# A change to a kernel

A Trainium2 kernel in raw Bass. Each change is traced through the code before it is run; then its result is given, and at the end why.

## The inputs

From the reference program:

~~~python
D_MODEL = 1024
BATCH = 1
SEQ = 256
DEPTH = 2
N_A_LAYERS = DEPTH // 2
N_B_LAYERS = DEPTH - N_A_LAYERS
D_FF = 2816
FFN_HALF = 0.5
EPS = 1e-6
MEM_TOKENS = 256
MEM_HEADS = 4
MEM_HEAD_DIM = 64
MEM_WIDTH = MEM_HEADS * MEM_HEAD_DIM
MIX_WIDTH = D_MODEL - MEM_WIDTH
CONV_CH = MIX_WIDTH
CONV_WIDTH = 3
MLA_HEADS = 6
QK_NOPE_DIM = 128
QK_ROPE_DIM = 64
QK_HEAD_DIM = QK_NOPE_DIM + QK_ROPE_DIM
V_HEAD_DIM = 128
Q_LORA_RANK = 384
KV_LORA_RANK = 256
ROPE_THETA = 10000.0
Q_BLOCK = 128
MEM_LEN = 256
D_RG = 1024
RG_BLOCKS = 4
RG_BLOCK = D_RG // RG_BLOCKS
RG_C = 8.0
CONV_W = 4
D_ML = 1024
ML_HEADS = 4
ML_HEAD_DIM = D_ML // ML_HEADS
ML_CHUNK = 128
D_XA = 1024
XA_HEADS = 4
XA_HEAD_DIM = D_XA // XA_HEADS
N_BRANCH = 3
N_IN = 2 * D_RG + 2 * D_ML + 2 * ML_HEADS + D_XA + N_BRANCH * D_MODEL
D_FF_2 = 3584
N_EXPERTS = 8
TOP_K = 2
MOE_BLOCK = 128
N_DENSE = (DEPTH + 1) // 2
N_MOE = DEPTH // 2
_drawn_inputs = setup_inputs
def setup_inputs(seed=0):
    out = dict(first_inputs(seed))
    for name, value in second_inputs(seed + 1).items():
        if name != "x":
            out[name + "_2"] = value
    return out
def setup_inputs(seed=0):
    import zlib
    import numpy as np
    out = dict(_drawn_inputs(seed))
    spreads = {}
    factors = {'mem_norm_g': 8.0,
     'g_mem_q': 8.0,
     'g_mem_k': 8.0,
     'g_q_lora': 8.0,
     'g_q_nope': 8.0,
     'g_q_rope': 8.0,
     'kv_norm_g': 6.234,
     'g_ckv': 7.4,
     'g_k_nope': 8.0,
     'g_k_rope': 8.0,
     'conv_rg_b_2': 182.032,
     'rg_b_a_2': 200.0,
     'rg_b_x_2': 200.0,
     'conv_ml_b_2': 11.475,
     'ml_b_i_2': 64.0,
     'ml_norm_g_2': 23.34,
     'mem_norm_g_2': 8.0,
     'b_merge_2': 3.699,
     'router_b_2': 39.36,
     'conv_rg_w_2': 22.352,
     'rg_w_a_2': 64.0,
     'rg_w_x_2': 64.0,
     'rg_lambda_2': 64.0,
     'norm_ffn_g_2': 8.0,
     'w_br_rg_2': 8.0}
    for name, (base, spread) in spreads.items():
        noise = np.random.default_rng([zlib.crc32(name.encode()), seed]).standard_normal(out[name].shape)
        drawn = base * np.exp(spread * noise) if base else spread * noise
        out[name] = jnp.asarray(drawn.astype(out[name].dtype))
    for name, factor in factors.items():
        out[name] = (out[name] * factor).astype(out[name].dtype)
    return out
~~~

## The kernel

This version passes the check below. Parts that the changes do not touch are left out, as marked.

~~~python
from contextlib import ExitStack
import numpy as np
import concourse.bass as bass
from concourse import mybir
F32 = mybir.dt.float32
F32R = mybir.dt.float32r
I32 = mybir.dt.int32
ACT = mybir.ActivationFunctionType
ALU = mybir.AluOpType
AXX = mybir.AxisListType.X
PARTS = 128
TOK = 256
TT = TOK // PARTS
D = 1024
KT = D // PARTS
# ... lines 16 to 24 left out
HEADS, HD = 4, 256
EXPERTS = 8
SLOTS = 128
CHUNK = 512
NCHUNK = D_FF2 // CHUNK
UNIT = 16 * PARTS
BODY = 6
RING = 3
HALVES = 3
HALF = UNIT // 2
NEG = -1e30
TWO_PI = 2.0 * np.pi
def unit_plan():
# ... lines 38 to 49 left out
    total = sum(n for _, n in plan)
# ... lines 51 to 56 left out
PLAN, START, DENSE_UNITS = unit_plan()
# ... lines 58 to 103 left out
EXPERT_UNITS = 6 * NCHUNK
def param_plan():
    cols = [("norm_g", 6 * KT), ("mem_norm_g", 2 * KT), ("g_mem_q", 2), ("g_mem_k", 2), ("conv_w", 3 * CT),
# ... lines 107 to 110 left out
            ("b_merge", 2 * 3 * KT), ("norm_ffn_g", 2 * KT), ("final_g", KT), ("w_if", 2 * KT * 2 * HEADS),
            ("b_if", 4), ("router_w", KT * EXPERTS), ("router_b", EXPERTS)]
# ... lines 113 to 115 left out
        at += n
    return out, at
PARAM, PARAM_COLS = param_plan()
# ... lines 119 to 125 stand in the diff
        at += n
    return out, at
CONST, CONST_COLS = const_plan()
def constants():
    c = np.zeros((PARTS, CONST_COLS), np.float32)
    def put(name, a):
        at, n = CONST[name]
        c[:, at:at + n] = a.reshape(PARTS, n)
    p = np.arange(PARTS)
    put("ident", np.eye(PARTS))
# ... lines 136 to 144 left out
    put("before", (p[:, None] < p[None, :]).astype(np.float32))
    put("slot", np.broadcast_to(p[None, :].astype(np.float32), (PARTS, PARTS)))
    own = p[:, None] + PARTS * np.arange(TT)[None, :]
    other = np.arange(TOK)
    put("causal", np.where(other[None, None, :] <= own[:, :, None], 0.0, NEG))
    put("causal_t", np.where(other[None, None, :] >= own[:, :, None], 0.0, NEG))
    pick = np.zeros((PARTS, HEADS, TOK), np.float32)
    for h in range(HEADS):
        pick[h, h, :] = 1.0
# ... lines 154 to 159 stand in the diff
        self[name] = self.get(name, 0) + n
        return self[name]
    def now(self, name):
        return self.get(name, 0)
def two_blocks(nc, stream, experts, params, consts, positions, x_in, mem1, mem2, out):
    mem2_in = mem2
    ctx = ExitStack()
    with ctx:
        def sb(name, shape, dt=F32):
            return ctx.enter_context(nc.sbuf_tensor(name, shape, dt))
        def sem(name):
            return ctx.enter_context(nc.semaphore(name))
        ring = sb("ring", [PARTS, RING, UNIT])
# ... lines 173 to 185 left out
        par = sb("par", [PARTS, PARAM_COLS])
        con = sb("con", [PARTS, CONST_COLS])
        rs = sb("rs", [PARTS, 6 * TOK])
        sg = sb("sg", [PARTS, 2, 512])
        hid = sb("hid", [PARTS, 2, 512])
        at_s, at_p = hid[:, 0, :], hid[:, 1, :]
        at_t = sb("at_t", [PARTS, 512])
        small = sb("small", [PARTS, 6])
        lamt = sb("lamt", [PARTS, 7, 2 * KT])
# ... lines 195 to 201 stand in the diff
        def padded(i, tiles, pad):
            return page_of[i][:, 0:tiles * (TOK + pad)].rearrange("p (k t) -> p k t", k=tiles)
        def P(name, i=0, n=1):
            at = PARAM[name][0] + i
            return par[:, at:at + n]
        def C(name, i=0, n=None):
            at, size = CONST[name]
            return con[:, at + i:at + i + (size if n is None else n)]
        X, H, SQ = page(0), page(1), page(2)
        ones = C("ones", 0, PARTS)
        pick = C("pick").rearrange("p (h t) -> p h t", h=HEADS)
        unit_full = [sem(f"unit_full{i}") for i in range(RING)]
        unit_done = sem("unit_done")
        bank_read = [sem(f"bank_read{i}") for i in range(3)]
        first_done = sem("first_done")
        hi_ready = sem("hi_ready")
        lo_ready = sem("lo_ready")
        half_normed = sem("half_normed")
# ... lines 220 to 225 stand in the diff
        hid_step = sem("hid_step")
        quad_read = sem("quad_read")
        loaded = sem("loaded")
# ... lines 229 to 237 left out
        x_ready = sem("x_ready")
# ... lines 239 to 267 left out
        xt_done = sem("xt_done")
        xt_ready = sem("xt_ready")
# ... lines 270 to 272 left out
        sel_ready = sem("sel_ready")
# ... lines 274 to 283 left out
        moe_hi = sem("moe_hi")
        moe_lo = sem("moe_lo")
# ... lines 286 to 295 left out
        def wait(eng, s, value):
            if type(value) is int and value <= 0:
                return
            eng.wait_ge(s, value)
        class Steps:
            def __init__(self, eng, s):
                self.eng, self.s, self.n = eng, s, 0
            def did(self, ins):
                ins.then_inc(self.s, 1)
                self.n = self.n + 1
            def wait(self):
                wait(self.eng, self.s, self.n)
        def wait_read(eng, p):
            eng.wait_ge(bank_read[p % 3], p // 3 + 1)
# ... lines 310 to 312 left out
        def wait_last_read(eng, u0, b):
            p = max((p for p in range(SLOT[u0]) if p % 3 == b), default=-1)
            wait(eng, bank_read[b], p // 3 + 1)
        def ffn_unit(u0, i):
            return u0 if type(i) is int and i == 0 else u0 + 3 * i - 1
        def by_pairs(eng, n, peel, body):
            for i in range(peel):
                body(i, i % 2)
            pairs = (n - peel) // 2
            with eng.Fori(0, pairs) as r:
                for s in range(2):
                    body(2 * r + (peel + s), s)
            for i in range(peel + 2 * pairs, n):
                body(i, i % 2)
        def two(b):
            return b[:, :].rearrange("p (m t) -> p m t", m=2)
# ... lines 329 to 334 stand in the diff
        rs_x, rs_m, rs_xx = rs[:, 4 * TOK:5 * TOK], rs[:, 3 * TOK:4 * TOK], rs[:, 5 * TOK:6 * TOK]
        mem_k, mem_v, mem_q = page(10)[:, 4:6, :], page(10)[:, 6:8, :], page(11)[:, 6:8, :]
        Y_conv, Y_mla = page(5), page(7)
# ... lines 338 to 354 left out
        x2 = tokens(3, D)
# ... lines 356 to 361 left out
        w_hi = [expert_parts[:, i, 0:UNIT] for i in range(RING)]
        w_lo = [expert_parts[:, RING, 0:UNIT], expert_parts[:, RING + 1, 0:UNIT],
                half_lo[:, 0:2, :].rearrange("p h c -> p (h c)")]
        @block.sync
        def _(sp):
            sp.dma_start(X, x_in).then_inc(x_loaded, 16)
            sp.dma_start(con[:], consts).then_inc(loaded, 16)
            sp.dma_start(par[:], params).then_inc(loaded, 16)
            for s in range(RING):
                sp.dma_start(ring[:, s, :], stream[STREAM[s], :, :]).then_inc(unit_full[s], 16)
            sp.dma_start(mem_raw, mem1).then_inc(mem_in, 16)
            sp.dma_start(mem2, mem2_in).then_inc(mem_loaded, 16)
            def reload(u, r=0):
                if SPLIT[u - RING]:
                    sp.wait_ge(lo_ready, 2 * BODY * r + 2 * (RANK[u - RING] + 1))
                else:
                    sp.wait_ge(unit_done, BODY * r + (u - RING + 1))
                at = STREAM[u] if type(r) is int else bass.ds(BODY * r + STREAM[u], 1)
                sp.dma_start(ring[:, u % RING, :], stream[at, :, :]).then_inc(unit_full[u % RING], 16)
# ... lines 381 to 388 left out
            def expert_load(s, r, before=0):
                sp.wait_ge(moe_lo, 2 * BODY * r + 2 * (before + s - RING + 1))
                sp.dma_start(ring[:, s % RING, :], experts[s if type(r) is int else bass.ds(BODY * r + s, 1), :, :])\
                  .then_inc(unit_full[s % RING], 16)
            for s in range(RING):
                sp.wait_ge(unit_done, EU0 + s - RING + 1)
                sp.dma_start(ring[:, s, :], experts[s, :, :]).then_inc(unit_full[s], 16)
# ... lines 396 to 401 left out
            passes = sp.value_load(cnt[0:1, 0:1], min_val=EXPERTS, max_val=2 * EXPERTS)
# ... lines 403 to 407 left out
            sp.dma_start(out, H).then_inc(stored, 16)
            sp.wait_ge(stored, 16)
        @block.gpsimd
        def _(pool):
            pool.dma_start(angle[:, 0, :].bitcast(I32), positions).then_inc(pos_loaded, 16)
            def low(u, r=0):
                for s in range(2):
                    h = 2 * RANK[u] + s
                    pool.wait_ge(hi_ready, 2 * BODY * r + (h + 1))
                    nc.gpsimd.tensor_tensor(half_lo[:, h % HALVES, :], ring[:, u % RING, s * HALF:(s + 1) * HALF],
                                            half_hi[:, h % HALVES, :].bitcast(F32), ALU.subtract).then_inc(lo_ready, 1)
# ... lines 419 to 433 left out
        def _(pe):
            t = Tally()
            mm = nc.tensor.matmul
# ... lines 437 to 447 left out
            def split_columns(b, u, r=0, fresh=False):
                for m in range(2):
                    w_hi, w_lo = half(u, m, r)
# ... lines 451 to 457 left out
            def column_half(b, u, m):
                w_hi, w_lo = half(u, m)
# ... lines 460 to 464 left out
            def opening(first, second=None):
                n = t.add("entry", 1)
                parts = [first + (0,), first + (1,)] + ([second + (0,)] if second else [])
                for i, (b, u, m) in enumerate(parts):
                    w_hi, w_lo = half(u, m)
# ... lines 470 to 476 left out
                for i, (b, u, m) in enumerate(parts):
                    w_hi, w_lo = half(u, m)
# ... lines 479 to 645 left out
            def x_norm():
                stream_norm()
                wait_normed()
# ... lines 649 to 725 left out
            for l in range(2):
# ... lines 727 to 753 left out
                def block_diagonal(src, u):
                    w = unit(u)
                    pe.wait_ge(quad_read, t.now("quad"))
# ... lines 757 to 762 left out
                    last.then_inc(unit_done, 1)
                    t.add("quad", 1)
                pe.wait_ge(y_ready, t.now("y"))
                w = unit(U["wv"][0])
                pe.wait_ge(quad_read, t.now("quad"))
# ... lines 768 to 773 left out
                last.then_inc(unit_done, 1)
# ... lines 775 to 784 left out
                pe.wait_ge(quad_read, t.now("quad"))
                pe.wait_ge(rows_ready, l + 1)
                def ml_scores(h, n):
                    wait(pe, w_ready, n - 1)
# ... lines 789 to 798 left out
                def ml_sums(h, n):
                    wait(pe, so_ready, n - 1)
# ... lines 801 to 824 left out
                project(H, U["gr"])
                project(H, U["gm"])
                pe.wait_ge(y_ready, t.add("y", 1))
                project(rg_r, U["brr"])
                if l == 0:
                    norm(KT, KT, ones)
                pe.wait_ge(normed, ml_normed)
                project(ml_y, U["brm"])
                pe.wait_ge(merged_ready, l + 1)
# ... lines 834 to 857 stand in the diff
            mm(bank[7][:, 8:16], C("before"), chosen[:, 8:16], start=True, stop=False)
            mm(bank[7][:, 8:16], ones, chosen[:, 0:8], start=False, stop=True)
            mm(bank[7][:, 16:24], ones, chosen[:, 0:8], start=True, stop=False)
            mm(bank[7][:, 16:24], ones, chosen[:, 8:16], start=False, stop=True).then_inc(pos_done, 1)
            pe.wait_ge(cnt_ready, 1)
            passes = pe.value_load(cnt[0:1, 0:1], min_val=EXPERTS, max_val=2 * EXPERTS)
# ... lines 864 to 873 left out
                    last = nc.tensor.transpose(bank[7][:, m * PARTS:(m + 1) * PARTS], onehot[:, 2 + m, :], C("ident"))
# ... lines 875 to 887 left out
            with pe.Fori(0, passes) as n:
                def expert_half(u, s, c):
                    pe.wait_ge(moe_lo, 2 * EXPERT_UNITS * n + 24 * c + (2 * u + s + 1))
                    return w_hi[u % RING], w_lo[u % RING]
                def columns(u, b, c=0):
                    for k in range(KT):
                        if k % 2 == 0:
                            hi, lo = expert_half(u + k // 4, k // 2 % 2, c)
                        cols = slice((k % 4) * CHUNK, (k % 4 + 1) * CHUNK)
                        last = products(b[:, :], xs_hi[:, k, :], xs_lo[:, k, :], hi[:, cols], lo[:, cols], k == 0, k == KT - 1)
                        if k % 4 == 3:
                            last.then_inc(unit_done, 1)
# ... lines 900 to 905 left out
                def down(i, u, c=0):
                    pe.wait_ge(ht_ready, NCHUNK * n + 2 * c + (i + 1))
                    for k in range(4):
                        hi, lo = expert_half(u + k // 2, k % 2, c)
# ... lines 910 to 914 left out
                        if k % 2:
                            last.then_inc(unit_done, 1)
# ... lines 917 to 942 left out
        def _(act):
# ... lines 944 to 947 left out
            def roots(nk, gs, dim, dst=rs, at=0, guard=True):
# ... lines 949 to 951 left out
                for j in range(0, nk // gs, 2):
                    n = min(2, nk // gs - j)
                    act.wait_ge(ss_ready, t.add("rs", 1))
                    nc.scalar.activation(dst[:, (at + j) * TOK:(at + j + n) * TOK], bank[3][:, 0:n * TOK], ACT.Sqrt,
                                         bias=C("eps"), scale=1.0 / dim).then_inc(rs_ready, 1)
# ... lines 957 to 964 left out
            def hi(u, s, h, r=0):
# ... lines 966 to 1065 left out
            def x_norm():
                norm(X, KT, KT, D, stream=x_ready, before=4 * t.now("x") - 4)
# ... lines 1068 to 1070 left out
            def gain(name, i):
                return lambda k: P(name, i * KT + k)
# ... lines 1073 to 1136 left out
            def read_out(u, j, dst, func, bias=None):
                b, read = bank[SLOT[u[j]] % 3], bank_read[SLOT[u[j]] % 3]
                def work():
                    if bias is None:
                        last = nc.scalar.activation(dst[:, 2 * j:2 * j + 2, :], two(b), func)
                    else:
                        for s in range(2):
                            last = nc.scalar.activation(dst[:, 2 * j + s, :], b[:, s * TOK:(s + 1) * TOK], func,
                                                        bias=bias(2 * j + s))
# ... lines 1146 to 1178 left out
            for l in range(2):
# ... lines 1180 to 1215 left out
                def beside(h):
                    for j in ((1, 2), (3, 4), (5, 6), (7,))[h]:
                        gate_x(j)
                attention(HEADS, beside, lambda: gate_x(0))
                def quads(w_, copy):
                    act.wait_ge(unit_done, U[w_][0] + 1)
# ... lines 1222 to 1252 left out
                act.wait_ge(quad_read, t.now("quad"))
                for i in range(KT):
                    nc.scalar.activation(rg_a[:, i, :], rg_r[:, i, :], ACT.Exp, scale=lamt[:, 5, l * KT + i:l * KT + i + 1])
                for h in range(HEADS):
# ... lines 1257 to 1261 left out
                    if h == 1:
                        for i in range(KT):
                            last = nc.scalar.activation(rg_r[:, i, :], rg_r[:, i, :], ACT.Tanh,
                                                        scale=lamt[:, 6, l * KT + i:l * KT + i + 1])
                        steps.did(last)
                    if h == 2:
                        steps.wait()
                        nc.scalar.activation(rg_r[:, :, :], rg_r[:, :, :], ACT.Sqrt).then_inc(rg_ready, 1)
# ... lines 1270 to 1273 left out
                nc.scalar.activation(SQ[:, :, :], ml_h[:, :, :], ACT.Square).then_inc(sq_ready, 1)
                quads("wx", lambda: recurrent(rg_i, "b_x"))
                wait(act, normed, t.add("norm", 1) - 1)
                for j in (0, 2):
                    act.wait_ge(ss_ready, t.add("rs", 1))
                    nc.scalar.activation(rs[:, j * TOK:(j + 2) * TOK], bank[3][:, 0:2 * TOK], ACT.Sqrt,
                                         bias=C("eps"), scale=1.0 / HD).then_inc(rs_ready, 1)
# ... lines 1281 to 1284 left out
                for j in range(4):
                    read_out(U["gm"], j, gml, ACT.Sigmoid, lambda i: P("b_merge", (l * 3 + 1) * KT + i))
                for j in range(4):
                    done(U["brr"][j])
                if l == 0:
                    act.wait_ge(mem_loaded, 32)
                    norm(mem2, KT, KT, D)
                for j in range(4):
                    done(U["brm"][j])
                t.add("x", 1)
# ... lines 1295 to 1302 stand in the diff
                                            bias=rt[:, 4, m:m + 1])
# ... lines 1304 to 1316 stand in the diff
                        act.wait_ge(moe_hid, NCHUNK * n + 2 * c + (i - 1))
                    nc.scalar.activation(sg[:, i % 2, :], bank[2 * (i % 2)][:, :], ACT.Silu).then_inc(moe_sg, 1)
                def turned(i, c=0):
                    act.wait_ge(ht_done, NCHUNK * n + 2 * c + (i + 1))
# ... lines 1321 to 1342 stand in the diff
            t = Tally()
            v = nc.vector
            steps = Steps(dve, dve_step)
            def did(ins):
                steps.did(ins)
                steps.wait()
            def tick(s, n=1, at=0):
                v.memset(mark[:, at:at + 1], 0.0).then_inc(s, n)
            def norm(src, nk, gs, g, dst, signal=normed, split=False, r=rs, at=0):
# ... lines 1352 to 1362 left out
                if split:
                    n = t.add("split", 1)
                    for i in range(2):
                        dve.wait_ge(h_hi_ready, 2 * n - 1 + i)
                        v.tensor_tensor(h_lo[:, 4 * i:4 * i + 4, :], H[:, 4 * i:4 * i + 4, :],
                                               h_hi[:, 4 * i:4 * i + 4, :].bitcast(F32), ALU.subtract).then_inc(h_split, 1)
            def x_norm(name, i, split=True):
                norm(X, KT, KT, lambda k: P(name, i * KT + k), H, split=split)
            def both(a, n=2):
                return a.unsqueeze(1).broadcast_to([PARTS, n, TOK])
            def x_low(g, j):
                dve.wait_ge(xg_hi, 4 * t.now("entry") + j + 1)
# ... lines 1375 to 1385 left out
            def ffn(u0, nf, scale, beside=()):
                h0 = t.now("hid")
                pair = ffn_banks(u0)
                def hidden(i, odd):
                    dve.wait_ge(unit_done, ffn_unit(u0, i) + 1)
                    v.tensor_tensor(sg[:, odd, :].rearrange("p (m t) -> p m t", m=2), two(bank[pair[odd][0]]), both(rs_x),
                                    ALU.mult).then_inc(gate_scaled, 1)
                    dve.wait_ge(unit_done, ffn_unit(u0, i) + 2)
# ... lines 1394 to 1408 left out
                dve.wait_ge(unit_done, u0 + 3 * nf)
                for j in range(4):
                    v.scalar_tensor_tensor(X[:, 2 * j:2 * j + 2, :], two(bank[4 + j]), scale,
                                           X[:, 2 * j:2 * j + 2, :], ALU.mult, ALU.add).then_inc(x_ready, 1)
                t.add("x", 1)
            def attention(heads, scale, mask, put, early=None, between=None):
                def score(h):
                    n = t.add("score", 1)
                    dve.wait_ge(sc_done, n)
                    wait(dve, e_ready, n - 1)
# ... lines 1419 to 1428 left out
                for h in range(heads):
# ... lines 1430 to 1441 left out
                    put(h).then_inc(y_ready, 1)
            def read_out(u, j, dst, by=None):
                p = SLOT[u[j]]
                dve.wait_ge(unit_done, u[j] + 1)
                if by is None:
                    ins = v.tensor_copy(dst[:, 2 * j:2 * j + 2, :], two(bank[p % 3]))
# ... lines 1448 to 1462 stand in the diff
            def convolve(src, tiles, taps, w, b, dst):
                did(v.memset(src[:, :, 0:taps - 1], 0.0))
                for tap in range(taps):
                    for i in range(tiles):
                        x_ = src[:, i, tap:tap + TOK]
                        if tap == 0 and b is None:
                            ins = v.tensor_scalar(dst[:, i, :], x_, w(tap, i), None, ALU.mult)
                        elif tap == 0:
                            ins = v.tensor_scalar(dst[:, i, :], x_, w(tap, i), b(i), ALU.mult, ALU.add)
                        else:
                            ins = v.scalar_tensor_tensor(dst[:, i, :], x_, w(tap, i), dst[:, i, :], ALU.mult, ALU.add)
# ... lines 1474 to 1485 left out
            def gain(name, i):
                return lambda k: P(name, i * KT + k)
            dve.wait_ge(loaded, 32)
            dve.wait_ge(x_loaded, 16)
            def angles():
# ... lines 1491 to 1493 left out
                did(v.tensor_scalar(ang, ang, C("inv_freq"), None, ALU.mult))
# ... lines 1495 to 1498 left out
                for i, shift in ((1, 0.0), (2, 0.25)):
# ... lines 1500 to 1508 left out
                    ins = v.tensor_scalar(red, red, 3.1415925, -3.1415925, ALU.min, ALU.max)
                    if i == 1:
                        did(ins)
                    else:
                        ins.then_inc(sin_in, 1)
            def rope(src, tiles, dst):
                dve.wait_ge(sin_ready, 1)
                for i in range(tiles):
# ... lines 1517 to 1520 left out
                    dve.wait_ge(rope_read, t.now("rope"))
# ... lines 1522 to 1570 left out
            def convolution(j):
                wait_read(dve, SLOT[conv[4 + j]])
                for tap in range(3):
                    for i in (2 * j, 2 * j + 1):
                        x_, w = conv_u[:, i, tap:tap + TOK], P("conv_w", tap * CT + i)
                        if tap == 0:
                            ins = v.tensor_scalar(conv_y[:, i, :], x_, w, None, ALU.mult)
                        else:
                            ins = v.scalar_tensor_tensor(conv_y[:, i, :], x_, w, conv_y[:, i, :], ALU.mult, ALU.add)
# ... lines 1580 to 1675 left out
            for l in range(2):
# ... lines 1677 to 1686 left out
                for j in range(4):
                    wait_read(dve, SLOT[U["mu"][j]])
                    for tap in range(4):
                        for i in (2 * j, 2 * j + 1):
                            x_, w = mu[:, i, tap:tap + TOK], P("conv_ml_w", (l * 4 + tap) * KT + i)
                            if tap == 0:
                                ins = v.tensor_scalar(ml_c[:, i, :], x_, w, P("conv_ml_b", l * KT + i), ALU.mult, ALU.add)
                            else:
                                ins = v.scalar_tensor_tensor(ml_c[:, i, :], x_, w, ml_c[:, i, :], ALU.mult, ALU.add)
                        if tap < 3:
                            did(ins)
                ins.then_inc(mix_in, 1)
# ... lines 1699 to 1713 left out
                def put(h):
                    return v.tensor_copy(yx[:, 2 * h:2 * h + 2, :], two(bank[7]))
                attention(HEADS, HD ** -0.5, None, put, None, gate_rows)
                wait_read(dve, SLOT[U["ax"][3]])
                convolve(ax, KT, 4, lambda tap, i: P("conv_rg_w", (l * 4 + tap) * KT + i),
                         lambda i: P("conv_rg_b", l * KT + i), rg_c).then_inc(mix_in, 1)
# ... lines 1720 to 1725 left out
                for h in range(HEADS):
                    n = n0 + h
                    dve.wait_ge(we_ready, n)
                    v.tensor_tensor(at_t[:, :], at_p[:, :], bank[5][:, :], ALU.mult).then_inc(w_ready, 1)
# ... lines 1730 to 1738 left out
                dve.wait_ge(so_ready, t.now("ml"))
                wait_read(dve, SLOT[U["mo"][3]])
                v.tensor_tensor(ml_h[:, :, :], ml_h[:, :, :], mo[:, :, :], ALU.mult).then_inc(ml_ready, 1)
                def first(j):
                    p = SLOT[U["brx"][j]]
                    dve.wait_ge(unit_done, U["brx"][j] + 1)
                    v.tensor_tensor(merged[:, 2 * j:2 * j + 2, :], two(bank[p % 3]), gx[:, 2 * j:2 * j + 2, :],
                                    ALU.mult).then_inc(bank_read[p % 3], 1)
                def gated(name, gate):
                    for j in range(4):
                        p = SLOT[U[name][j]]
                        dve.wait_ge(unit_done, U[name][j] + 1)
                        v.tensor_tensor(at_s[:, :], two(bank[p % 3]).rearrange("p m t -> p (m t)"),
                                        gate[:, 2 * j:2 * j + 2, :].rearrange("p m t -> p (m t)"), ALU.mult)\
                         .then_inc(bank_read[p % 3], 1)
# ... lines 1754 to 1770 left out
                gated("brr", gr)
                if l == 0:
                    norm(mem2, KT, KT, lambda k: P("mem_norm_g2", KT + k), mem2)
# ... lines 1774 to 1803 stand in the diff
            did(v.tensor_reduce(rt[:, 5, 0:2], ew.rearrange("p (m e) -> p m e", m=TT), AXX, ALU.add))
            did(v.reciprocal(rt[:, 5, 0:2], rt[:, 5, 0:2]))
            did(v.memset(picks[:, :, 2 * EXPERTS:], -1.0))
            pm, gg = picks[:, 0:TT, :], picks[:, TT:2 * TT, :]
            for m in range(TT):
                for r in range(2):
                    last = v.tensor_scalar(gg[:, m, 8 * r:8 * r + 8], ew[:, m * 8:m * 8 + 8], rt[:, 5, m:m + 1], None, ALU.mult)
            did(last)
            dve.wait_ge(pos_done, 1)
            did(v.scalar_tensor_tensor(rank, bank[7][:, 0:16], 1.0, chosen, ALU.add, ALU.mult))
            for m in range(TT):
                for r in range(2):
                    last = v.tensor_scalar(pm[:, m, 8 * r:8 * r + 8], rank[:, m * 8:m * 8 + 8], -1.0 - r * SLOTS, None, ALU.add)
# ... lines 1817 to 1825 stand in the diff
                for m in range(TT):
                    v.tensor_scalar(onehot[:, m, :], C("slot"), pm[:, m, at], None, ALU.is_equal)
                    last = v.tensor_scalar(onehot[:, 2 + m, :], C("slot"), pm[:, m, at], gg[:, m, at], ALU.is_equal, ALU.mult)
                last.then_inc(pick_ready, 1)
            def gathered(n, ahead):
                for half in range(2):
# ... lines 1832 to 1835 left out
                    v.tensor_tensor(xs_lo[:, part, :], got, xs_hi[:, part, :].bitcast(F32), ALU.subtract).then_inc(xs_ready, 1)
            def taken(n):
                dve.wait_ge(unit_done, EXPERT_UNITS * n + EU0)
                for s in range(2):
                    last = v.tensor_copy(ye[:, 0, s * 512:(s + 1) * 512], bank[5 + s][:, :])
                last.then_inc(ye_ready, 1)
            def scattered(n):
                for j in range(4):
                    dve.wait_ge(sc_out, 4 * n + (j + 1))
# ... lines 1845 to 1870 stand in the diff
                    v.tensor_tensor(hid[:, i % 2, :], sg[:, i % 2, :], bank[2 * (i % 2) + 1][:, :], ALU.mult).then_inc(moe_hid, 1)
                def turned(i, c=0):
                    dve.wait_ge(ht_hi_ready, NCHUNK * n + 2 * c + (i + 1))
                    v.tensor_tensor(hT_lo[:, i % 2, :], bank[4][:, :], hT_hi[:, i % 2, :].bitcast(F32), ALU.subtract)\
# ... lines 1875 to 1901 stand in the diff
def _columns(w):
    k, m = w.shape
    return w.reshape(k // PARTS, PARTS, m // 256, 256).transpose(2, 1, 0, 3).reshape(-1, PARTS, UNIT)
# ... lines 1905 to 1934 left out
def kernel(**inputs):
# ... lines 1936 to 1977 left out
    def put(name, x):
        at, n = PARAM[name]
        par[:, at:at + n] = x
# ... lines 1981 to 2010 left out
~~~

## The check

Each version is built for the chip and then run in the instruction-level simulator with its race detector on. The run must end, and the outputs must be finite and agree with the reference within bounds. A version can fail by a data race, a semaphore race, a deadlock, NaN or inf, wrong values, a read of memory that it has not written, or a refusal by the build. The simulator fills memory that was never written with NaN and refuses most reads of bytes that still belong to an earlier tile.

## Change 1, to the kernel above

~~~diff
--- before.py
+++ after.py
@@ -119,7 +119,7 @@
 def const_plan():
     cols = [("ident", PARTS), ("ones", 256), ("blocks", PARTS), ("rot", PARTS), ("before", PARTS),
             ("slot", PARTS), ("causal", TT * TOK), ("causal_t", TT * TOK), ("pick", HEADS * TOK),
-            ("inv_freq", 1), ("eps", 1)]
+            ("inv_freq", 1), ("eps", 1), ("lower", EXPERTS * EXPERTS)]
     at, out = 0, {}
     for name, n in cols:
         out[name] = (at, n)
@@ -154,6 +154,8 @@
     put("pick", pick)
     put("inv_freq", (np.float32(10000.0) ** (-np.arange(0, ROPE, 2, dtype=np.float32) / np.float32(ROPE)))[p % 32])
     put("eps", np.full(PARTS, EPS))
+    e = np.arange(EXPERTS)
+    put("lower", np.broadcast_to((e[None, :] < e[:, None]).astype(np.float32), (PARTS, EXPERTS, EXPERTS)))
     return c
 class Tally(dict):
     def add(self, name, n):
@@ -195,7 +197,8 @@
         rt = sb("rt", [PARTS, 7, 2 * EXPERTS])
         picks = sb("picks", [PARTS, 2 * TT, 2 * EXPERTS + 1])
         mark = sb("mark", [1, 4])
-        cnt = sb("cnt", [1, 1], I32)
+        sq_sum = sb("sq_sum", [PARTS, TOK])
+        cnt = sb("cnt", [1, 2], I32)
         bank = [ctx.enter_context(nc.psum_tensor(f"bank{i}", [PARTS, 512], F32)) for i in range(8)]
         def page(i, tiles=KT, width=TOK):
             return page_of[i][:, 0:tiles * width].rearrange("p (k t) -> p k t", k=tiles)
@@ -220,6 +223,11 @@
         xg_hi = sem("xg_hi")
         xg_lo = sem("xg_lo")
         gate_scaled = sem("gate_scaled")
+        xg_ready = sem("xg_ready")
+        router_sq = sem("router_sq")
+        sum_ready = sem("sum_ready")
+        tok_sum = sem("tok_sum")
+        tok_root = sem("tok_root")
         mem_in = sem("mem_in")
         h_hi_ready = sem("h_hi_ready")
         h_split = sem("h_split")
@@ -329,6 +337,7 @@
         def tokens(i, width):
             return page_of[i][:, 0:TT * width].rearrange("p (m c) -> p m c", m=TT)
         EU0 = DENSE_UNITS
+        turned_in = (4, 5, 0, 1)
         def MEM_HALF(a, h):
             return a[64 * (h % 2):64 * (h % 2) + 64, h // 2, :]
         mem_raw, mem_n = page(3), (page(5), page(9))
@@ -834,24 +843,32 @@
                 project(merged, U["wo"])
                 if l == 0:
                     ffn(AT["ffn2"][0], D_FF2 // 256)
-                else:
-                    x_norm()
             for u in AT["pad"]:
                 w = unit(u)
                 mm(bank[0][:, 0:4], w[:, 0:PARTS], w[:, 0:4], start=True, stop=True).then_inc(unit_done, 1)
-            for k in range(0, KT, 2):
-                wait(pe, xt_ready, k // 2 - 1)
-                for m in range(TT):
-                    for s in range(2):
-                        last = nc.tensor.transpose(bank[4 + k // 2 % 2][:, (2 * m + s) * PARTS:(2 * m + s + 1) * PARTS],
-                                                   H[:, k + s, m * PARTS:(m + 1) * PARTS], C("ident"))
-                last.then_inc(xt_done, 1)
             rw = P("router_w", 0, KT * EXPERTS).rearrange("p (k e) -> p k e", k=KT)
             for m in range(TT):
                 for k in range(KT):
+                    if m == 0 and k % 2 == 0:
+                        pe.wait_ge(xg_ready, k // 2 + 1)
                     last = mm(bank[6][:, m * EXPERTS:(m + 1) * EXPERTS], H[:, k, m * PARTS:(m + 1) * PARTS], rw[:, k, :],
                               start=k == 0, stop=k == KT - 1)
+                if m == 0:
+                    pe.wait_ge(sum_ready, 1)
+                    for c in range(TT):
+                        total = mm(bank[3][:, c:c + 1], sq_sum[:, c * PARTS:(c + 1) * PARTS], ones[:, 0:1],
+                                   start=True, stop=True)
+                    total.then_inc(tok_sum, 1)
             last.then_inc(route_done, 1)
+            for k in range(0, KT, 2):
+                for b in range(3):
+                    if turned_in[k // 2] == b:
+                        wait_last_read(pe, DENSE_UNITS, b)
+                for m in range(TT):
+                    for s in range(2):
+                        last = nc.tensor.transpose(bank[turned_in[k // 2]][:, (2 * m + s) * PARTS:(2 * m + s + 1) * PARTS],
+                                                   H[:, k + s, m * PARTS:(m + 1) * PARTS], C("ident"))
+                last.then_inc(xt_done, 1)
             pe.wait_ge(sel_ready, 1)
             chosen = rt[:, 2, :]
             mm(bank[7][:, 0:8], C("before"), chosen[:, 0:8], start=True, stop=True)
@@ -1295,8 +1312,18 @@
                 if l == 0:
                     opening_by_units(gain("norm_ffn_g", 0), AT["ffn2"][0])
                     ffn_x(AT["ffn2"][0], D_FF2 // 256)
-                else:
-                    x_norm()
+            for j in range(4):
+                act.wait_ge(x_ready, 4 * t.now("x") - 4 + j + 1)
+                nc.scalar.activation(SQ[:, 2 * j:2 * j + 2, :], X[:, 2 * j:2 * j + 2, :], ACT.Square).then_inc(router_sq, 1)
+            act.wait_ge(tok_sum, 1)
+            nc.scalar.activation(rt[:, 6, 0:TT], bank[3][:, 0:TT], ACT.Sqrt, bias=C("eps"), scale=1.0 / D).then_inc(tok_root, 1)
+            def high(u, c=0, n=0):
+                act.wait_ge(unit_full[u % RING], (16 * EXPERT_UNITS // RING) * n + (12 * 16 // RING) * c + 16 * ((EU0 + u) // RING + 1))
+                act.wait_ge(unit_done, EXPERT_UNITS * n + 12 * c + (EU0 + u - RING + 1))
+                for s in range(2):
+                    nc.scalar.activation(w_hi[u % RING][:, s * HALF:(s + 1) * HALF], ring[:, u % RING, s * HALF:(s + 1) * HALF],
+                                         ACT.Copy).then_inc(moe_hi, 1)
+            high(0)
             act.wait_ge(lg_ready, 1)
             for m in range(TT):
                 last = nc.scalar.activation(rt[:, 3, m * 8:m * 8 + 8], rt[:, 0, m * 8:m * 8 + 8], ACT.Exp,
@@ -1304,13 +1331,10 @@
             last.then_inc(lge_ready, 1)
             act.wait_ge(cnt_ready, 1)
             passes = act.value_load(cnt[0:1, 0:1], min_val=EXPERTS, max_val=2 * EXPERTS)
-            with act.Fori(0, passes) as n:
-                def high(u, c=0):
-                    act.wait_ge(unit_full[u % RING], (16 * EXPERT_UNITS // RING) * n + (12 * 16 // RING) * c + 16 * ((EU0 + u) // RING + 1))
-                    act.wait_ge(unit_done, EXPERT_UNITS * n + 12 * c + (EU0 + u - RING + 1))
-                    for s in range(2):
-                        nc.scalar.activation(w_hi[u % RING][:, s * HALF:(s + 1) * HALF], ring[:, u % RING, s * HALF:(s + 1) * HALF],
-                                             ACT.Copy).then_inc(moe_hi, 1)
+            final = act.value_load(cnt[0:1, 1:2], min_val=EXPERTS - 1, max_val=2 * EXPERTS - 1)
+            for u in range(1, RING):
+                high(u)
+            def expert(n, more):
                 def silu(i, c=0):
                     act.wait_ge(unit_done, EXPERT_UNITS * n + 12 * c + (EU0 + (2 if i == 0 else 6 * i)))
                     if i >= 2:
@@ -1321,22 +1345,27 @@
                     nc.scalar.activation(hT_hi[:, i % 2, :], bank[4][:, :], ACT.Copy).then_inc(ht_hi_ready, 1)
                 def chunk(i, c=0):
                     for k in range(4):
-                        high(6 * i - 2 + k, c)
+                        high(6 * i - 2 + k, c, n)
                     silu(i, c)
                     turned(i - 1, c)
                     for k in range(4, 6):
-                        high(6 * i - 2 + k, c)
-                for u in range(4):
-                    high(u)
+                        high(6 * i - 2 + k, c, n)
+                high(3, 0, n)
                 silu(0)
                 chunk(1)
                 with act.Fori(0, 2) as c:
                     for s in range(2):
                         chunk(2 + s, c)
                 chunk(6)
-                high(40)
-                high(41)
+                high(40, 0, n)
+                high(41, 0, n)
                 turned(6)
+                if more:
+                    for u in range(RING):
+                        high(u, 0, n + 1)
+            with act.Fori(0, final) as n:
+                expert(n, True)
+            expert(final, False)
             norm(X, KT, KT, D, stream=moe_x, before=4 * passes + 4)
         @block.vector
         def _(dve):
@@ -1448,15 +1477,19 @@
                 else:
                     ins = v.tensor_tensor(dst[:, 2 * j:2 * j + 2, :], two(bank[p % 3]), both(by), ALU.mult)
                 ins.then_inc(bank_read[p % 3], 1)
-            def add_x(u, g=None):
+            def add_x(u, g=None, beside=None):
                 for j in range(4):
                     p = SLOT[u[j]]
                     dve.wait_ge(unit_done, u[j] + 1)
-                    v.tensor_tensor(X[:, 2 * j:2 * j + 2, :], two(bank[p % 3]), X[:, 2 * j:2 * j + 2, :], ALU.add)\
-                     .then_inc(bank_read[p % 3], 1)
+                    ins = v.tensor_tensor(X[:, 2 * j:2 * j + 2, :], two(bank[p % 3]), X[:, 2 * j:2 * j + 2, :], ALU.add)
+                    ins.then_inc(bank_read[p % 3], 1)
+                    if beside:
+                        wait_read(dve, p)
                     tick(x_ready, at=j)
                     if g:
                         x_low(g, j)
+                    if beside:
+                        beside(j)
                 if g:
                     t.add("entry", 1)
                 t.add("x", 1)
@@ -1774,30 +1807,57 @@
                 wait_read(dve, SLOT[U["gm"][3]])
                 gated("brm", gml)
                 tick(merged_ready)
-                add_x(U["wo"], gain("norm_ffn_g", 0) if l == 0 else None)
-                if l == 1:
-                    x_norm("norm_ffn_g", l, False)
+                def router_in(j):
+                    for k in (2 * j, 2 * j + 1):
+                        last = v.tensor_scalar(H[:, k, :], X[:, k, :], P("norm_ffn_g", KT + k), None, ALU.mult)
+                    last.then_inc(xg_ready, 1)
+                    dve.wait_ge(router_sq, j + 1)
+                    if j == 2:
+                        did(v.tensor_reduce(sq_sum[:, :], SQ[:, 0:6, :].rearrange("p k t -> p t k"), AXX, ALU.add))
+                    if j == 3:
+                        did(v.tensor_tensor(sq_sum[:, :], sq_sum[:, :], SQ[:, 6, :], ALU.add))
+                        v.tensor_tensor(sq_sum[:, :], sq_sum[:, :], SQ[:, 7, :], ALU.add).then_inc(sum_ready, 1)
                 if l == 0:
+                    add_x(U["wo"], gain("norm_ffn_g", 0))
                     ffn(AT["ffn2"][0], D_FF2 // 256, 1.0)
-            for k in range(0, KT, 2):
-                dve.wait_ge(xt_done, k // 2 + 1)
-                v.tensor_copy(x2[:, :, k * PARTS:(k + 2) * PARTS], two(bank[4 + k // 2 % 2])).then_inc(xt_ready, 1)
+                else:
+                    add_x(U["wo"], None, router_in)
+            tok = rt[:, 6, 0:TT]
+            dve.wait_ge(tok_root, 1)
+            did(v.reciprocal(tok, tok))
             lg, rank, chosen, ew, gate = rt[:, 0, :], rt[:, 1, :], rt[:, 2, :], rt[:, 3, :], rt[:, 6, :]
             dve.wait_ge(route_done, 1)
             for m in range(TT):
-                last = v.tensor_tensor(lg[:, m * 8:m * 8 + 8], bank[6][:, m * 8:m * 8 + 8], P("router_b", 0, EXPERTS), ALU.add)
+                last = v.scalar_tensor_tensor(lg[:, m * 8:m * 8 + 8], bank[6][:, m * 8:m * 8 + 8], tok[:, m:m + 1],
+                                              P("router_b", 0, EXPERTS), ALU.mult, ALU.add)
             did(last)
             v.tensor_reduce(rt[:, 4, 0:2], lg.rearrange("p (m e) -> p m e", m=TT), AXX, ALU.max, negate=True)\
              .then_inc(lg_ready, 1)
-            did(v.memset(rank, 0.0))
-            for e in range(EXPERTS):
+            def pairs(a):
+                return a.rearrange("p (m e f) -> p m e f", m=TT, e=EXPERTS)
+            above, level = pairs(at_t[:, 0:128]), pairs(at_t[:, 128:256])
+            lg2 = lg.rearrange("p (m e) -> p m e", m=TT)
+            others = lg2.unsqueeze(2).broadcast_to([PARTS, TT, EXPERTS, EXPERTS])
+            own = lg2.unsqueeze(3).broadcast_to([PARTS, TT, EXPERTS, EXPERTS])
+            lower = C("lower").rearrange("p (e f) -> p e f", e=EXPERTS).unsqueeze(1).broadcast_to([PARTS, TT, EXPERTS, EXPERTS])
+            v.tensor_tensor(above, others, own, ALU.is_gt)
+            did(v.tensor_tensor(level, others, own, ALU.is_equal))
+            did(v.tensor_tensor(level, level, lower, ALU.mult))
+            did(v.tensor_tensor(above, above, level, ALU.add))
+            did(v.tensor_reduce(rank.rearrange("p (m e) -> p m e", m=TT), above, AXX, ALU.add))
+            v.tensor_scalar(chosen, rank, 1.5, None, ALU.is_lt).then_inc(sel_ready, 1)
+            for k in range(0, KT, 2):
+                dve.wait_ge(xt_done, k // 2 + 1)
                 for m in range(TT):
-                    for lo, hi, op in ((0, e + 1, ALU.is_lt), (e + 1, EXPERTS, ALU.is_le)):
-                        if lo < hi:
-                            ins = v.scalar_tensor_tensor(rank[:, m * 8 + lo:m * 8 + hi], lg[:, m * 8 + lo:m * 8 + hi],
-                                                         lg[:, m * 8 + e:m * 8 + e + 1], rank[:, m * 8 + lo:m * 8 + hi], op, ALU.add)
-                did(ins)
-            v.tensor_scalar(chosen, rank, 1.5, None, ALU.is_lt).then_inc(sel_ready, 1)
+                    last = v.tensor_scalar(x2[:, m, k * PARTS:(k + 2) * PARTS],
+                                           bank[turned_in[k // 2]][:, m * 256:(m + 1) * 256], tok[:, m:m + 1], None, ALU.mult)
+                last.then_inc(xt_ready, 1)
+            def low(u, c=0, n=0):
+                for s in range(2):
+                    dve.wait_ge(moe_hi, 2 * EXPERT_UNITS * n + 24 * c + (2 * u + s + 1))
+                    v.tensor_tensor(w_lo[u % RING][:, s * HALF:(s + 1) * HALF], ring[:, u % RING, s * HALF:(s + 1) * HALF],
+                                    w_hi[u % RING][:, s * HALF:(s + 1) * HALF].bitcast(F32), ALU.subtract).then_inc(moe_lo, 1)
+            low(0)
             dve.wait_ge(sel_ready, 1)
             dve.wait_ge(lge_ready, 1)
             did(v.tensor_tensor(ew, ew, chosen, ALU.mult))
@@ -1817,9 +1877,11 @@
             did(last)
             did(v.tensor_reduce(rt[:, 4, 2:3], bank[7][:, 16:24], AXX, ALU.max))
             did(v.tensor_scalar(rt[:, 4, 3:4], rt[:, 4, 2:3], SLOTS + 0.5, float(EXPERTS), ALU.is_gt, ALU.mult))
+            v.tensor_scalar(cnt[0:1, 1:2], rt[0:1, 4, 3:4], float(EXPERTS - 1), None, ALU.add)
             v.tensor_scalar(cnt[0:1, 0:1], rt[0:1, 4, 3:4], float(EXPERTS), None, ALU.add).then_inc(cnt_ready, 1)
             dve.wait_ge(cnt_ready, 1)
             passes = dve.value_load(cnt[0:1, 0:1], min_val=EXPERTS, max_val=2 * EXPERTS)
+            final = dve.value_load(cnt[0:1, 1:2], min_val=EXPERTS - 1, max_val=2 * EXPERTS - 1)
             tick(moe_x, 4)
             def choose(n, ahead):
                 at = slice(0, 1) if type(n) is int else bass.ds(n + ahead, 1)
@@ -1845,26 +1907,20 @@
                     v.tensor_tensor(X[:, 2 * j:2 * j + 2, :], two(bank[2 + j % 2 * 2]), X[:, 2 * j:2 * j + 2, :], ALU.add)\
                      .then_inc(moe_x, 1)
             choose(0, 0)
+            low(1)
             gathered(0, 0)
+            low(2)
             did(v.memset(scat[:, 0, :], 0.0))
             for s in range(2):
                 did(v.memset(bank[5 + s][:, :], 0.0))
-            with dve.Fori(0, passes) as n:
-                def low(u, c=0):
-                    for s in range(2):
-                        dve.wait_ge(moe_hi, 2 * EXPERT_UNITS * n + 24 * c + (2 * u + s + 1))
-                        v.tensor_tensor(w_lo[u % RING][:, s * HALF:(s + 1) * HALF], ring[:, u % RING, s * HALF:(s + 1) * HALF],
-                                        w_hi[u % RING][:, s * HALF:(s + 1) * HALF].bitcast(F32), ALU.subtract).then_inc(moe_lo, 1)
-                low(0)
-                low(1)
-                low(2)
-                taken(n)
-                low(3)
-                low(4)
-                scattered(n)
+            def expert(n, more):
                 dve.wait_ge(gt_done, n + 1)
                 v.tensor_copy(scat[:, 0, :], bank[7][:, 0:TOK]).then_inc(gt_ready, 1)
                 choose(n, 1)
+                taken(n)
+                low(3, 0, n)
+                low(4, 0, n)
+                scattered(n)
                 def hidden(i, c=0):
                     dve.wait_ge(moe_sg, NCHUNK * n + 2 * c + (i + 1))
                     dve.wait_ge(unit_done, EXPERT_UNITS * n + 12 * c + (EU0 + (4 if i == 0 else 6 * i + 2)))
@@ -1875,27 +1931,33 @@
                      .then_inc(ht_ready, 1)
                 def chunk(i, c=0):
                     for k in range(4):
-                        low(6 * i - 2 + k, c)
+                        low(6 * i - 2 + k, c, n)
                     turned(i - 1, c)
                     for k in range(4, 6):
-                        low(6 * i - 2 + k, c)
+                        low(6 * i - 2 + k, c, n)
                     hidden(i, c)
-                low(5)
+                low(5, 0, n)
                 hidden(0)
                 for u in range(6, 8):
-                    low(u)
+                    low(u, 0, n)
                 turned(0)
                 for u in range(8, 10):
-                    low(u)
+                    low(u, 0, n)
                 hidden(1)
                 with dve.Fori(0, 2) as c:
                     for s in range(2):
                         chunk(2 + s, c)
                 chunk(6)
-                low(40)
-                low(41)
+                low(40, 0, n)
+                low(41, 0, n)
                 turned(6)
                 gathered(n, 1)
+                if more:
+                    for u in range(RING):
+                        low(u, 0, n + 1)
+            with dve.Fori(0, final) as n:
+                expert(n, True)
+            expert(final, False)
             taken(passes)
             scattered(passes)
             norm(X, KT, KT, lambda k: P("final_g", k), H, final_ready)
~~~

### Trace

1. Hunks in order.
 - `const_plan`/`constants`: adds "lower" (64 columns).
 - Buffers: `sq_sum` [128,256], `cnt` becomes [1,2].
 - Semaphores: `xg_ready`, `router_sq`, `sum_ready`, `tok_sum`, `tok_root`; list `turned_in = (4,5,0,1)`.
 - PE: last `x_norm` removed; router matmuls into bank 6 come before the transposes; token sums go into bank 3 columns 0:2; transposes use banks 4, 5, 0, 1.
 - ACT: squares of X into SQ, root into `rt[:,6,0:2]`, `high(0)` early, `high(1)`/`high(2)` before the loop, body `expert(n, more)`, loop of `final` trips plus one peeled call.
 - DVE: `add_x(..., beside)`, `router_in`, new ranking in `at_t`, scaled `x2` copies, early `low`, `cnt[1]`, and a reordered expert body (gate copy and `choose` before `taken` and `scattered`).

2. Constant. "lower" gives row e, column f = 1 where f < e. `above[e,f]` is lg[f] > lg[e], and `level` is equality times lower. The old code added 1 to lanes lo..e (lane ≤ e) when lane < lg[e], and to lanes above e when lane ≤ lg[e]. So a tie favours the lower index in both. The rank agrees. `con` is sized by CONST_COLS and loaded under `loaded`.

3. Router norm. Does ACT read X before it is written? In `add_x` the X write increments `bank_read`, DVE waits through `wait_read(dve, p)`, then ticks `x_ready`. ACT waits `4 * t.now("x") - 4 + j + 1` and squares tiles 2j, 2j+1. `router_in(j)` waits `router_sq` at j+1. At j = 2 it reduces SQ 0:6, needing three increments and having waited for 3. At j = 3 it adds tiles 6 and 7 after waiting for 4. Each in-place step follows a `did`. Closed.

4. Bank 3. PE writes it after `sum_ready` = 1, which needs all four `router_sq`. Earlier ACT reads of bank 3 precede those on the ACT queue, which is strict FIFO by the Trainium skill's TensorE page. The second column's start flag clears written bits but not data, as the PSUM page says, and column 0 is already a complete single-matmul group. ACT reads after `tok_sum`; DVE inverts after `tok_root`. Logits become raw * tok + b, and `x2` is scaled per token after transposition, so the normalisation is equivalent.

5. Transposes. Banks 0 and 1 are guarded by `wait_last_read(pe, DENSE_UNITS, b)`. Banks 4 and 5 were already written at this stage in the old code, and PE has now passed `sum_ready`, which follows the completed `wo` work. Each of the four transpose groups uses its own bank, so no `xt_ready` wait is needed between them.

6. Pad units. `mm(bank[0][:, 0:4], ...)` now follows `project(merged, U["wo"])` with no `x_norm` between. Is bank 0 still unread? The four `wo` slots cover all three banks; the last three outputs can be unread when PE issues the pad. If `AT["pad"]` is nonempty and `unit(u)` waits only for the load, this is a race with `add_x`. The plan lines and `unit` are left out, so the length of the pad is unknown. Possible fault, not established.

7. Early `high(0)`. It writes `w_hi[0]` in `expert_parts`, whose backing is left out. The dense projections have finished by `tok_sum`; H is still being read by PE. No printed line places `expert_parts` on H. `low(0)` runs after the `x2` copies.

8. Counts. `cnt[1]` is written before `cnt[0]`, whose completion increments `cnt_ready`; both are on DVE in order. With 8 passes, `final` = 7: trips n = 0..6, then `expert(7, False)`. Tail `high(u,0,n+1)` for n = 0, u = 0 waits `unit_full[0]` at 224 + 16*(EU0/3+1), the value the old trip 1 used when EU0 divides by 3. `moe_hi` for `low(0,0,1)` is 84+1. These match, and the same holds for trips 3 and 6; the peeled call adds no unit 42.

9. Expert body on DVE. Old order: `low(0..2)`, `taken(n)`, `low(3)`, `low(4)`, `scattered(n)`, then
 `dve.wait_ge(gt_done, n + 1)` and `v.tensor_copy(scat[:, 0, :], bank[7][:, 0:TOK])`.
 New order: wait `gt_done`, copy `scat`, `choose(n, 1)`, then `taken(n)` and `scattered(n)`.
 Which expert's gates does `scattered(n)` need? Before the loop `scat[:, 0, :]` is zero and banks 5 and 6 are zero, so `taken(0)` moves zeros. `taken(n)` waits `unit_done` at 42n + EU0 and copies the result of expert n-1 to `ye`. After the loop `taken(passes)` and `scattered(passes)` handle expert passes-1, with the gates last copied at trip passes-1. Hence the copy at trip n holds expert n's gates, while `scattered(n)` belongs to expert n-1.

10. By hand. Trip 0: `scat` = gates 0, `ye` = 0, contribution 0. Trip 1: `scat` is overwritten with gates 1, then `taken(1)` puts expert 0's output into `ye` and raises `ye_ready`. The scatter of that output can follow only `ye_ready`, so it uses gates 1. Trip 4 pairs output 3 with gates 4; trip 7 pairs output 6 with gates 7. Only the final scatter pairs output 7 with gates 7. Is there a second gate buffer? Both writers name index 0, and PE's part is untouched by the diff, so nothing keeps the old gates.

11. Could the order hang instead? If PE issues its `gt_done` transposes of trip n after a scatter waiting on `ye_ready`, DVE waits for `gt_done` and PE for `ye_ready`, for ever. Those PE lines are left out. The printed transpose of `onehot[:, 2 + m, :]` stands before `with pe.Fori(0, passes)`, in a helper beside the preliminary gather. That suggests the gates are turned together with the gather, ahead of the next scatter. Then `gt_done` arrives and there is no hang. The copy is then ordered before the scatter through `ye_ready`, so no race is reported either.

12. `choose(n, 1)` overwrites `onehot` after `gt_done` n+1, as before. `gathered(n, 1)` keeps its place before the tail `low` calls, and `low(0..2, 0, n+1)` follows it as the old next trip did.

13. Weighing. The gate copy moved ahead of `taken`/`scattered` cannot give right results: it either mixes the gates of neighbouring experts or hangs, depending on the PE order. The helper's position favours the first. The pad write to bank 0 could be met earlier as a race if pads exist. The forecast is finite but wrong values, with deadlock next.

Verdict before the run: it gives wrong values (chance of passing: 5 in 100).

### Result

The version failed with a data race.

~~~text
PsumBankConflict: PSUM bank conflict (core 0): DVE READ(bank0) and the earlier PE WRITE(bank0) both use PSUM bank 0, partitions 0-31, and nothing orders them: the earlier instruction is PE instruction #13758 and engine DVE is only synchronized with PE instructions through #13756.
Prior Instruction I-11977 :  PE Matmult wait:S[unit_full1]>=1760 out=[dt.float32@bank0_set:[[512, 128], [1, 4]]] in=[dt.float32@ring_set+2048:[[6144, 128], [1, 4]], dt.float32@ring_set+2048:[[6144, 128], [1, 128]]] start_tensor_calc=True stop_tensor_calc=True tile_size=(128, 128) tile_position=(0, 0)  update:S[unit_done]++1
Current Instruction I-17074 : DVE TensorTensor wait:S[unit_done]>=327 out=[dt.float32@kept_set+1536:[[14504, 128], [1, 512]]] in=[dt.float32@bank0_set:[[512, 128], [1, 512]], dt.float32@kept_set+1536:[[14504, 128], [1, 512]]] op=AluOpType.add  update:S[bank_read0]++1
~~~

## Trying a fix

Step 6 found it: PE #13758 is the pad Matmult, DVE's unread bank0 operand is `wo[3]` (destination offset 1536, wait 327). PE needs that slot's `bank_read` before padding; `wait_read` supplies exactly it. Steps 9 and 10 also hold: the gate copy belongs after `scattered(n)`.

~~~diff
--- before.py
+++ after.py
@@ -844,4 +844,6 @@
                 if l == 0:
                     ffn(AT["ffn2"][0], D_FF2 // 256)
+                else:
+                    wait_read(pe, SLOT[U["wo"][3]])
             for u in AT["pad"]:
                 w = unit(u)
@@ -1915,11 +1917,11 @@
                 did(v.memset(bank[5 + s][:, :], 0.0))
             def expert(n, more):
-                dve.wait_ge(gt_done, n + 1)
-                v.tensor_copy(scat[:, 0, :], bank[7][:, 0:TOK]).then_inc(gt_ready, 1)
-                choose(n, 1)
                 taken(n)
                 low(3, 0, n)
                 low(4, 0, n)
                 scattered(n)
+                dve.wait_ge(gt_done, n + 1)
+                v.tensor_copy(scat[:, 0, :], bank[7][:, 0:TOK]).then_inc(gt_ready, 1)
+                choose(n, 1)
                 def hidden(i, c=0):
                     dve.wait_ge(moe_sg, NCHUNK * n + 2 * c + (i + 1))
~~~

The pad can start only after DVE has read `wo[3]`, the last occupant of bank 0, and that read waits for no pad, so no cycle arises. The restored gate order pairs expert n-1's output with its own gates and is the order PE's unchanged loop already worked with. Neither edit adds an increment or memory. What remains is unseen aliasing under the early `high(0)` or the router buffers, and the new rounding of the logits. Chance of passing: 77 in 100.

The patched version passed the check.

The passing run confirms that the pads no longer meet an unread `wo[3]` result and that the old gate order works in this version; neither hunk was run alone, so the need for the second rests on the code, in which PE's scatter and gate lines are left out, and the patched version was not run on a chip. The wait cures the race: it orders the pads after the read of `wo[3]` that they must follow. The second hunk takes back the early gate copy, which is a part of the change.

## Why change 1 failed

The deciding rule is in the message and on the Trainium skill's PSUM page: two engines on one bank and quadrant must be ordered. Before the change, the PE branch `else: x_norm()` likely held the pads behind `add_x`; its body is partly left out. A chip could meet a collision, or lose columns 0 to 3 of the unread result. For the gates, a buffer may be refilled only after its last consumer.

The trace in hindsight. Step 6 reached the faulty place and saw that `x_norm` no longer stood before the pad. It filed the race as not established, and step 13 ranked it below the gate order. Step 6 had the banks right; the length of the pad and what `unit` waits for stand on left-out lines. The message settles both: a pad matmul ran, and it waited only for `unit_full1`. The pads also come before any expert trip, so their race is met first, and the forecast of wrong values in step 13 was false.

Steps 9 and 10 describe a second fault. Its outcome, wrong values or the deadlock of step 11, was not run alone.

To carry over. When a change removes a norm or other phase in which one engine waited for another, take the waiting engine's next access to each PSUM bank that both use, dummy matmuls included, and name the wait, or chain of waits, that now orders it after the other engine's last access there.
